# A change to a kernel

A Trainium2 kernel in raw Bass. Each change is traced through the code before it is run; then its result is given, and at the end why.

## The inputs

From the reference program:

~~~python
D_MODEL = 1024
BATCH = 1
SEQ = 512
DEPTH = 1
DEC_BATCH = 8
DEC_SEQ = 4
PAST_LEN = 512
PAGE_SIZE = 128
MIX_WIDTH = D_MODEL
HG_HEADS = 4
HG_DIM = (MIX_WIDTH // 2) // HG_HEADS
HG_WIDTH = HG_HEADS * HG_DIM
HG_CHUNK = 32
MB_HEADS = 8
MB_DIM = (MIX_WIDTH - HG_WIDTH) // MB_HEADS
MB_WIDTH = MB_HEADS * MB_DIM
MB_BLOCK = 256
MB_TOPK = 3
MB_QBLK = 64
IN_WIDTHS = (HG_WIDTH, HG_WIDTH, HG_WIDTH, HG_WIDTH, MB_WIDTH, MB_WIDTH, MB_WIDTH)
IN_PROJ = sum(IN_WIDTHS)
MEM_LEN = 256
XA_HEADS = 4
XA_DIM = D_MODEL // XA_HEADS
N_GROUPS = 4
EXP_PER_GROUP = 8
N_EXPERTS = N_GROUPS * EXP_PER_GROUP
EXP_TOPK = 2
D_EXPERT = D_MODEL
MOE_BLK = 128
RMS_EPS = 1e-6
kernel_name = 'hymba_hgrn2_moba_hmoe_step'
~~~

The reference program's inputs, by name, type and shape:

~~~text
x_prompt: float32 [1, 512, 1024]
x_sample: float32 [8, 4, 1024]
state_hgrn: float32 [1, 8, 4, 128, 128]
cache_moba_k: float32 [1, 40, 128, 8, 64]
cache_moba_v: float32 [1, 40, 128, 8, 64]
cache_mem_k: float32 [1, 8, 256, 4, 256]
cache_mem_v: float32 [1, 8, 256, 4, 256]
page_table: int32 [8, 4]
mem_prompt: float32 [1, 256, 1024]
g_mix: float32 [1, 1024]
w_in: float32 [1, 1024, 3584]
hg_lb: float32 [2, 512]
hg_norm: float32 [1, 128]
w_out: float32 [1, 1024, 1024]
g_cross: float32 [1, 1024]
g_mem: float32 [1, 1024]
w_xq: float32 [1, 1024, 1024]
w_xk: float32 [1, 1024, 1024]
w_xv: float32 [1, 1024, 1024]
w_xo: float32 [1, 1024, 1024]
g_ffn: float32 [1, 1024]
w_grp: float32 [1, 1024, 4]
b_grp: float32 [1, 4]
w_exp: float32 [1, 1024, 32]
b_exp: float32 [1, 32]
w1: float32 [1, 32, 1024, 1024]
w3: float32 [1, 32, 1024, 1024]
w2: float32 [1, 32, 1024, 1024]
g_final: float32 [1024]
~~~

## The kernel

This version passes the check below. Parts that the changes do not touch are left out, as marked.

~~~python
from contextlib import ExitStack
import numpy as np
import concourse.bass as bass
from concourse import mybir
F32 = mybir.dt.float32
U32 = mybir.dt.uint32
I32 = mybir.dt.int32
ACT = mybir.ActivationFunctionType
ALU = mybir.AluOpType
AX = mybir.AxisListType.X
P = 128
D = 1024
# ... lines 13 to 16 left out
NS = NB * NQ
# ... lines 18 to 28 left out
NE = NG * EPG
# ... lines 30 to 93 left out
def plan_jobs():
# ... lines 95 to 115 left out
    all_of("V", "hq")
    add("A", "mq", "rows")
    all_of("A", "mq")
    all_of("A", "mkT")
    weights_inside(0)
    all_of("A", "mv")
    weights_inside(1)
    all_of("V", "hg", [0, 1, 2, 3])
    weights_inside(2)
    all_of("V", "hg", [4])
    all_of("A", "hi")
    weights_inside(3)
    all_of("A", "kdn", range(HG))
    add("A", "kds")
    def mem_job(n, i):
        add("AV"[i], "mem", n, i)
    turned("memT", TILES[:MT])
    for p in range(MB // 2 + 1):
        if p:
            for g in (2 * p - 2, 2 * p - 1):
                for k in range(NT):
                    add("A", "PT", g, k)
            add("A", "OT", p - 1)
        if p < MB // 2:
            for i in range(NT):
                for h in (2 * p, 2 * p + 1):
                    add("V", "S", h, i)
            mem_job(p, 0)
            all_of("V", "U", range(4 * p, 4 * p + 4))
            if p == 2:
                for c in range(4):
                    add("AV"[c % 2], "memKT", c)
            mem_job(p, 1)
            add("A", "o", p)
    def keys_turned(what, b, engines="AVAV"):
        for c in range(4):
            add(engines[c], what, b, c)
    keys_turned("KT", 0, "AAAA")
    keys_turned("KT", 1)
    add("A", "o", NT)
    all_of("A", "hgT", range(NT))
    all_of("V", "Us", range(8))
    add("V", "x1", 0, 0)
    keys_turned("KT", 2)
    add("V", "x1", 0, 1)
    add("A", "hgT", NT)
    keys_turned("KT", 3)
    add("V", "Sn", 0)
    add("V", "x1", 0, 2)
    keys_turned("KT", 4)
    add("A", "Pt", 0)
    add("V", "Ptn", 0)
    keys_turned("KT", 5)
    add("A", "Os", 0)
    add("V", "x1", 0, 3)
    keys_turned("KT", 6)
    add("V", "OsT", 0)
    keys_turned("KT", 7)
    add("V", "Sn", 1)
    add("V", "x1", 1, 0)
    add("A", "Pt", 1)
    add("V", "Ptn", 1)
    add("V", "x1", 1, 1)
    add("A", "Os", 1)
    turned("h2T", [(0, 0)])
    add("V", "OsT", 1)
    add("V", "x1", 1, 2)
    turned("h2T", [(1, 0)])
    add("V", "x1", 0, NT)
    add("V", "x1", 1, 3)
    turned("h2T", [(2, 0)])
    add("V", "x1", 1, NT)
    turned("h2T", [(3, 0)])
    def first_half(what, samples):
        for i, _ in TILES:
            add("V", what, 0, i)
            if i == 0:
                for name in samples:
                    add("V", *name)
    add("A", "xq", 0, 0)
    add("V", "xq", 0, 1)
    turned("h2T", [(NT, 0)])
    add("A", "xq", 0, 2)
    add("A", "xq", 0, "rows")
    add("V", "xq", 0, 3)
    add("A", "xq", 0, 4)
    add("A", "xq", 1, "rows")
    for c in range(5):
        add("AV"[c % 2], "xq", 1, c)
    for what, h in CROSS_ORDER:
        for n in range(2):
            add("V" if what == "XPT" else "A", what, h, n)
    for b in range(4):
        keys_turned("XKT", b)
    keys_turned("XKT", 4)
# ... lines 211 to 213 left out
    keys_turned("XKT", 5)
    add("V", "XOsT", 0, 0)
    add("V", "XOsT", 0, 1)
    for b in range(6, 8):
        keys_turned("XKT", b)
# ... lines 219 to 233 left out
class Banks:
    def __init__(self, nc, psum, sem):
        self.psum = psum
# ... lines 237 to 244 left out
        self.filled = sem("psum_filled")
        self.emptied = {"A": sem("act_emptied"), "V": sem("dve_emptied")}
    def bank(self, *name):
        return self.psum[BANKS[self.number[name] % RING]]
    def wait_filled(self, eng, *name):
        eng.wait_ge(self.filled, self.number[name] + 1)
# ... lines 251 to 270 left out
def step_kernel(nc, a):
    with ExitStack() as ctx:
# ... lines 273 to 283 left out
        ident = sb("ident", [P, P])
# ... lines 285 to 291 left out
        before = sb("before", [P, P])
# ... lines 293 to 302 left out
        nt = sb("nt", [P, 4, 27])
        hss = sb("hss", [P, 5, HG])
        hy0 = sb("hy0", [P, 5, HG])
        hnt = nt[:, :, 0:5 * HG].rearrange("p k (i h) -> p k i h", h=HG)
# ... lines 307 to 314 left out
        psum_t = ctx.enter_context(nc.psum_tensor("psum", [P, 8, 512], F32))
        psum = [psum_t[:, n, :] for n in range(8)]
# ... lines 317 to 435 left out
        J = Banks(nc, psum, sem)
# ... lines 437 to 459 left out
        qx_done = sem("qx_done")
# ... lines 461 to 463 left out
        xr_new = sem("xr_new")
# ... lines 465 to 471 left out
        late_sel_made, late_sum_full, late_sum_free = (sem(f"late_{n}") for n in ("selections_made", "sums_full", "sums_free"))
# ... lines 473 to 488 left out
        CONSTS = [(ident, "c_ident"), (maskd, "c_maskd"), (masko, "c_masko"), (masks, "c_masks"),
# ... lines 490 to 533 left out
                src = a[pool_name][0][bass.ds(pages[b][j], 1)].rearrange("a r h d -> (a r) (h d)")
                eng.dma_start(dst[:, j, :], src).then_inc(s, 16)
        @block.sync
        def _(sp):
            for i in range(NT):
                sp.dma_start(xr[:, i, :], x_rows[:, i, :]).then_inc(x_in[i], 16)
                if i == 0:
                    sp.dma_start(gain[:, :], a["g_mix"].to_broadcast([P, D])).then_inc(gain0_in, 16)
            sp.dma_start(xr[0:NS, NT, :], x_samp).then_inc(x_in[NT], 16)
            def weights(tag):
                n = WPOS[tag]
                name, col, _ = WBLOCKS[n]
                if n >= 2:
                    J.wait_filled(sp, *last[WBLOCKS[n - 2][2]])
                src = a[name][0].rearrange("(k p) n -> p k n", p=P)[:, :, 512 * col:512 * (col + 1)]
                if tag == "mk":
                    sp.dma_start(wslot[n % 2][:, 0:KC // 2, :], src[:, 0:KC // 2, :]).then_inc(w_first_in, 16)
                    sp.dma_start(wslot[n % 2][:, KC // 2:, :], src[:, KC // 2:, :]).then_inc(w_in[n % 2], 16)
                    return
                sp.dma_start(wslot[n % 2], src).then_inc(w_in[n % 2], 16)
            def value_pages(*batches):
                for b in batches:
                    load_pages(sp, pages, vbuf[b % 4], "cache_moba_v", b, v_in)
            def mem_values(batches):
                for b in batches:
                    sp.dma_start(xvbuf[b % 4], a["cache_mem_v"][0][b].rearrange("(m p) h d -> p m (h d)", p=P))\
                        .then_inc(xv_in, 16)
            def key_pages(b):
                load_pages(sp, pages, kbuf[b % 3], "cache_moba_k", b, k_in[b % 3])
            for tag in ("mk", "hf", "hq", "mq", "mv", "hg", "hi", "xk0", "xk1"):
                weights(tag)
            pages = [[sp.value_load(a["page_table"][b:b + 1, j:j + 1], min_val=0, max_val=NPHYS - 1)
                      for j in range(NPG)] for b in range(NB)]
            for tag in ("xv0", "xv1", "o0"):
                weights(tag)
            J.wait_filled(sp, "U", NCH - 1)
            key_pages(0)
            sp.wait_ge(qx_done, 1)
            J.wait_filled(sp, "S", MB - 1, NT - 1)
            key_pages(1)
            J.wait_filled(sp, "OT", 3)
            sp.wait_ge(out_mv, 32)
            key_pages(2)
            sp.wait_ge(s0_in, 16)
            value_pages(3)
            sp.wait_ge(out_memk[1], 16)
            value_pages(2)
            J.wait_filled(sp, "KT", 0, 3)
            key_pages(3)
            J.wait_filled(sp, "KT", 1, 3)
            key_pages(4)
            J.wait_filled(sp, "hgT", NT - 1)
            value_pages(0, 1)
            for b in (5, 6, 7):
                J.wait_filled(sp, "KT", b - 3, 3)
                key_pages(b)
                if b == 6:
                    weights("o1")
            J.wait_filled(sp, "Os", 0)
            value_pages(4, 5, 6, 7)
            J.wait_filled(sp, "Os", 1)
            weights("xq0")
            mem_values(range(3))
            for tag in ("xq1", "xo0", "xo1"):
                weights(tag)
            J.wait_filled(sp, "XS", XH - 1, 1)
            mem_values(range(3, 4))
            J.wait_filled(sp, "XOs", 0, 1)
            mem_values(range(4, 8))
            J.wait_filled(sp, "XOs", 1, 1)
            for r in range(2, 6):
                sp.dma_start(moe_place(r + 2), moe_chunk(r, int(r < 4))).then_inc(wm_in[r + 2], 16)
            sp.wait_ge(out_mv, 32)
            sp.wait_ge(out_memv, 16)
            for n in range(2):
                sp.dma_start(pairs_of_rows[2][n], moe_chunk(2, 0)[:, 2 * n:2 * n + 2, :]).then_inc(first_in[2], 16)
            J.wait_filled(sp, "XOsT", 1, 1)
            sp.dma_start(moe_place(3), moe_chunk(1, 1)).then_inc(wm_in[3], 16)
            def slot_of(half):
                J.wait_filled(sp, *last[f"xo{half}"])
                r = WPOS[f"xo{half}"] % 2
                sp.dma_start(moe_place(r), moe_chunk(r, 0)).then_inc(wm_in[r], 16)
            def behind_output(i):
                J.wait_filled(sp, "x2", 1, i)
                sp.dma_start(first_row(3, i), moe_chunk(3, 0)[:, i, :]).then_inc(first_in[3], 16)
            slot_of(0)
            for i in range(NT):
                if i == NT - 1:
                    slot_of(1)
                behind_output(i)
            J.wait_filled(sp, "logit", LAST_HALF[-1])
            sp.wait_ge(xg_in, 16)
            sp.dma_start(moe_place(2), moe_chunk(0, 1)).then_inc(wm_in[2], 16)
# ... lines 627 to 753 left out
        def _(act):
# ... lines 755 to 930 left out
                if p:
                    pair_out(p - 1)
                pair_probs(p)
                mem_evac(p, 0)
                if p in (1, 2):
                    keys_out(p - 1)
                if p == 2:
                    for c in (0, 2):
                        evac(memkT[:, 2 * c:2 * c + 2, :], "memKT", c, view=lambda s: s.rearrange("p (k t) -> p k t", k=2))
                head_squares(p)
            J.wait_emptied(act, "U", NCH - 1)
            act.dma_start(a["hg_prompt"][0, 0].rearrange("h k v -> k h v"), state[:, NCH % 6, :, :]).then_inc(out_s, 16)
            pair_out(MB // 2 - 1)
            J.wait_emptied(act, "o", NT - 1)
            act.activation(hy0[:, 0:NT, :], hss[:, 0:NT, :], ACT.Abs_reciprocal_sqrt, scale=1.0 / HD, bias=EPS).then_inc(o_root, 1)
            J.wait_emptied(act, "mem", 2, 1)
            J.wait_emptied(act, "mem", 3, 1)
            act.dma_start(a["xv_prompt"][0, 0].rearrange("(i p) h d -> p i (h d)", p=P), memv).then_inc(out_memv, 16)
            def keys_turned(b):
                if b >= 2:
                    act.wait_ge(sc_full, b // 2)
                for c in (range(4) if b == 0 else (0, 2)):
                    evac(kT[b % 2][:, c, :], "KT", b, c)
            def sample_exps(g):
                act.wait_ge(ss_max, g + 1)
                act.activation(sx, sx, ACT.Exp, bias=stat[:, 1, 0:1], accum_out=stat[:, 2, 0:1]).then_inc(ss_exp, 1)
            def sample_probs(g):
                if g:
                    J.wait_filled(act, "Os", g - 1)
                evac(ptS, "Pt", g, view=lambda s: s.rearrange("p (j n) -> p j n", j=NPG))
            def sample_out(g):
                if g:
                    J.wait_filled(act, "OsT", g - 1)
                evac(osb, "Os", g)
            keys_turned(0)
            keys_turned(1)
            head_squares(NT)
            J.wait_emptied(act, "o", NT)
            act.activation(hy0[:, NT, 0:1], hss[:, NT, 0:1], ACT.Abs_reciprocal_sqrt, scale=1.0 / HD, bias=EPS).then_inc(o_root, 1)
            for i in range(NT):
                turn_heads(i)
            keys_turned(2)
            turn_heads(NT)
            keys_turned(3)
            sample_exps(0)
            keys_turned(4)
            sample_probs(0)
            keys_turned(5)
            sample_out(0)
            keys_turned(6)
            keys_turned(7)
            sample_exps(1)
            sample_probs(1)
            def cross_norm_root(n):
                i = X1_HALF[n]
                J.wait_emptied(act, "x1", 1, i)
                norm_root(7 + n, xr[0:rows(i), i, :], hnx[n % 2][0:rows(i), :])
            cross_norm_root(0)
            cross_norm_root(1)
            sample_out(1)
            for n in range(2, 5):
                turned("h2T", X1_HALF[n - 2])
                J.wait_filled(act, "h2T", X1_HALF[n - 2], 1)
                cross_norm_root(n)
            turned("h2T", X1_HALF[3])
            def scaled_q(half, c):
                J.wait_filled(act, "xq", half, c)
                s = J.bank("xq", half, c)
                if c < 4:
                    ins = act.activation(qT[:, 4 * half + c, 0:SEQ], s, ACT.Copy, scale=XD ** -0.5)
                else:
                    ins = act.activation(qT[:, 4 * half:4 * half + 4, SEQ:TOK],
                                         s[:, 0:128].rearrange("p (c t) -> p c t", c=4), ACT.Copy, scale=XD ** -0.5)
                J.empties(ins, "xq", half, c)
            scaled_q(0, 0)
            turned("h2T", NT)
            scaled_q(0, 2)
            sample_rows("xq", 0)
            scaled_q(0, 4)
            sample_rows("xq", 1)
            for c in (0, 2, 4):
                scaled_q(1, c)
            def cross_exps(h):
                for i2 in range(2):
                    act.wait_ge(xs_max, 2 * h + i2 + 1)
                    s = J.bank("XS", h, i2)
# ... lines 1017 to 1039 left out
            def mem_exps(g):
                act.wait_ge(xs_max, 2 * XH + g + 1)
                act.activation(xsx, psum[6][:, 0:MEM], ACT.Exp, bias=stat[:, 1, 0:1], accum_out=stat[:, 2, 0:1])\
# ... lines 1043 to 1063 left out
            for n, i in enumerate(LAST_HALF):
# ... lines 1065 to 1074 left out
                st.did(act.activation(row, x, ACT.Copy, scale=nt[0:rows(i), 2, y]))
# ... lines 1076 to 1080 left out
            def rows_turned(j):
                act.wait_ge(xt_full, j + 1)
                for k in range(4):
                    ins = act.activation(xT[:, 4 + k, :], psum[1][:, P * k:P * (k + 1)], ACT.Copy, scale=gcol[:, 1, 4 + k:5 + k])
                ins.then_inc(xt_free, 1)
            def gate_exp(j, c):
# ... lines 1087 to 1090 left out
                act.activation(he[u], psum[2 + 2 * u], ACT.Exp, scale=-1.0).then_inc(up_exp, 1)
            def down(j, c, late=False):
                u = c % 2
                act.wait_ge(ht_full, 2 * j + (c + 1))
                act.activation(heT[u].rearrange("p c t -> p (c t)"), psum[6], ACT.Copy).then_inc(ht_free, 1)
                act.wait_ge(down_used, 4 * j + 2 * (c + 1))
                last = isinstance(j, int) and 2 * j + c == NE - 1
                act.activation((late_ys if late or last else ys)[u], psum[7], ACT.Copy).then_inc(y_free, 1)
# ... lines 1099 to 1118 left out
            def last_roots(first, new):
                for n, (i, _) in enumerate(LAST_SUMS):
                    act.wait_ge(xr_new, new(n))
                    rstd_root(first + n, xr[0:rows(i), i, :], D, yout[i][0:rows(i), :])
            act.activation(nt[0:1, 3, 20:21], ss[0:1, 0:1], ACT.Abs_reciprocal_sqrt)
# ... lines 1124 to 1141 left out
        def _(dve):
# ... lines 1143 to 1155 left out
            def norm_scale(n, src, out):
                r = src.shape[0]
                dve.wait_ge(rooted, n + 1)
                y = refined(y0[0:r, n:n + 1], ss[0:r, n:n + 1], D, [nt[0:r, k, n:n + 1] for k in range(3)], 1)
# ... lines 1160 to 1270 left out
            def sample_queries_apart():
# ... lines 1272 to 1278 left out
                ins.then_inc(qx_done, 1)
# ... lines 1280 to 1324 left out
            def sample_heads_normed():
                dve.wait_ge(o_root, 2)
                y = refined(hy0[:, NT, 0:1], hss[:, NT, 0:1], HD, [hnt[:, k, NT, 0:1] for k in range(3)], 1)
                dve.tensor_scalar(ghs, ghs, y, None, ALU.mult).then_inc(heads_done, 1)
# ... lines 1329 to 1390 left out
            def keys_turned(b):
                if b >= 2:
                    dve.wait_ge(sc_full, b // 2)
                for c in (1, 3):
                    evac(kT[b % 2][:, c, :], "KT", b, c)
            def sample_probs(g):
# ... lines 1397 to 1399 left out
                dve.tensor_tensor(sx[:, 0:PAST], sbias[:, 0:PAST], psum[6], ALU.add).then_inc(sc_free, 1)
                J.wait_filled(dve, "Sn", g)
                J.empties(dve.tensor_tensor(sx[:, PAST:], sbias[:, PAST + NS * g:PAST + NS * (g + 1)],
                                            J.bank("Sn", g)[:, 0:NS], ALU.add), "Sn", g)
                J.wait_emptied(dve, "Sn", g)
                dve.wait_ge(sc_free, g + 1)
                softmax_stats(sx, 0, ss_max)
                probs(sx, 0, ss_exp, g + 1, ss_prob)
            def new_probs_turned(g):
                if g:
                    J.wait_filled(dve, "Os", g - 1)
                evac(ptn[0:NS, :].rearrange("p (b m) -> p b m", b=4), "Ptn", g,
                     view=lambda s: s[0:NS, 0:P].rearrange("p (m b) -> p b m", b=4))
            def out_turned(g):
                J.wait_filled(dve, "OsT", g)
                s = J.bank("OsT", g).rearrange("p (c b m) -> p c b m", c=4, b=4)
                for h in range(MB):
                    rr = slice(64 * (h % 2), 64 * (h % 2) + 64)
                    ins = dve.tensor_copy(mixT[rr, 4 + h // 2, SEQ + 16 * g:SEQ + 16 * (g + 1)]
                                          .rearrange("p (b t) -> p b t", b=4), s[rr, h // 2, :, NQ * h:NQ * (h + 1)])
                J.empties(ins, "OsT", g)
            def add_rows(tag, half, i):
                J.wait_filled(dve, tag, half, i)
                x = xr[0:rows(i), i, 512 * half:512 * (half + 1)]
                if i < NT:
                    ins = dve.tensor_tensor(x, x, J.bank(tag, half, i), ALU.add)
                else:
                    for n in range(4):
                        c = slice(P * n, P * (n + 1))
                        ins = dve.tensor_tensor(x[:, c], x[:, c], J.bank(tag, half, i)[NS * n:NS * (n + 1), 0:P], ALU.add)
                J.empties(ins, tag, half, i)
            def first_half(what, meanwhile):
                for i, _ in TILES:
                    add_rows(what, 0, i)
                    if i == 0:
                        meanwhile()
            def cross_norm(n):
                i = X1_HALF[n]
                norm_scale(7 + n, xr[0:rows(i), i, :], hnx[n % 2][0:rows(i), :])
            keys_turned(1)
# ... lines 1440 to 1450 stand in the diff
            add_rows("x1", 0, 2)
            keys_turned(4)
            new_probs_turned(0)
            keys_turned(5)
            add_rows("x1", 0, 3)
            keys_turned(6)
            out_turned(0)
            keys_turned(7)
            sample_probs(1)
            add_rows("x1", 1, 0)
            new_probs_turned(1)
            add_rows("x1", 1, 1)
            dve.wait_ge(gain_in, 32)
            cross_norm(0)
            turned("h2T", 0)
            cross_norm(1)
            out_turned(1)
            add_rows("x1", 1, 2)
            turned("h2T", 1)
            cross_norm(2)
            add_rows("x1", 0, NT)
            add_rows("x1", 1, 3)
            turned("h2T", 2)
            cross_norm(3)
            add_rows("x1", 1, NT)
            turned("h2T", 3)
            cross_norm(4)
            for half in range(2):
                for c in (1, 3):
                    J.wait_filled(dve, "xq", half, c)
                    J.empties(dve.tensor_scalar(qT[:, 4 * half + c, 0:SEQ], J.bank("xq", half, c), XD ** -0.5, None,
                                                ALU.mult), "xq", half, c)
                    if half == 0 and c == 1:
                        turned("h2T", NT)
            def cross_stats(h):
                for i2 in range(2):
                    J.wait_filled(dve, "XS", h, i2)
                    if h >= 2:
                        J.wait_filled(dve, "XPT", h - 2, MT - 1)
                    softmax_stats(J.bank("XS", h, i2).rearrange("p (u m) -> p u m", u=2), 2 * i2 + 4 * (h % 2), xs_max, 2)
# ... lines 1491 to 1520 left out
            ins.then_inc(qx_done, 1)
# ... lines 1522 to 1526 left out
            def mem_probs(g):
# ... lines 1528 to 1530 left out
                softmax_stats(psum[6][:, 0:MEM], 0, xs_max)
# ... lines 1532 to 1563 left out
            def row_scale(n):
# ... lines 1565 to 1567 left out
                root, mean, tmp = y0[0:r, y], ss[0:r, y], [nt[0:r, k, y] for k in range(3)]
# ... lines 1569 to 1572 left out
            def experts_picked(n):
# ... lines 1574 to 1577 left out
                J.empties(dve.scalar_tensor_tensor(out=lg[0:r, :], in0=J.bank("logit", i)[0:r, 0:40],
                                                   scalar=nt[0:r, 2, 12 + n:13 + n], in1=R["bias"][0:r, :],
# ... lines 1580 to 1640 left out
            dve.tensor_scalar(table[:, 0:NE // 2], psum[6][:, 0:NE // 2], float(NONE), None, ALU.add).then_inc(routed, 1)
# ... lines 1642 to 1688 left out
            def slots_kept():
                dve.wait_ge(slots_tabled, 1)
                s = psum[7]
# ... lines 1692 to 1726 left out
            def rows_turned(j):
                dve.wait_ge(xt_full, j + 1)
                dve.tensor_tensor(xT[:, 0:4, :], psum[0].rearrange("p (k t) -> p k t", k=4),
                                  gcol[:, 1, 0:4].unsqueeze(2).to_broadcast([P, 4, P]), ALU.mult).then_inc(xt_free, 1)
            def gated_product(j, c):
# ... lines 1732 to 1738 left out
                dve.tensor_tensor(he[u], he[u], psum[2 + 2 * u], ALU.mult).then_inc(dve_moe, 1)
# ... lines 1740 to 1742 left out
                dve.tensor_tensor(h2[u], he[u], psum[3 + 2 * u], ALU.mult).then_inc(up_free, 1)
            def pair(j):
                gated_product(j, 0)
                sums_added(j, sum_full, sum_free, 5)
                rows_turned(j + 1)
                gated_product(j, 1)
                selections(j, sel, sel_made)
            rows_turned(0)
            gates_made()
            slots_kept()
            gated_product(0, 0)
            rows_turned(1)
            gated_product(0, 1)
            selections(0, sel, sel_made)
            with dve.Fori(1, NE // 2 - 1) as j:
                pair(j)
            n_ov = dve.value_load(ovi[0:1, 0:1], min_val=0, max_val=XBLK)
            j = NE // 2 - 1
            sums_added(j, sum_full, sum_free, 5)
            gated_product(j, 0)
            gated_product(j, 1)
            selections(j, [sel[0], late_sel[1]], sel_made)
            dve.wait_ge(gain_in, 48)
            dve.wait_ge(sum_free, 5 * (NE // 2 - 1))
            def last_sum_added(n):
                i, bank = LAST_SUMS[n]
                dve.wait_ge(sum_full, 5 * (NE // 2 - 1) + n + 1)
                (rows_added(i, bank) if i < NT else sample_rows_added(bank)).then_inc(xr_new, 1)
            def last_scaled(first, n):
                i = LAST_SUMS[n][0]
                norm_scale(first + n, xr[0:rows(i), i, :], yout[i][0:rows(i), :])
            last_sum_added(0)
            for n in range(5):
                if n < 4:
                    last_sum_added(n + 1)
                dve.wait_ge(xr_new, n + 1)
                last_scaled(17, n)
            with dve.If(n_ov > 0):
                with dve.Fori(NE // 2, NBLK // 2) as j:
                    with dve.If(2 * j - NE < n_ov):
                        rows_turned(j)
                        gated_product(j, 0)
# ... lines 1785 to 1793 stand in the diff
        def _(pe):
            def turn(what, i, n, ready, rows_src=None):
                r = rows(i)
                pe.wait_ge(normed, ready)
                src = hn[n % 2] if rows_src is None else rows_src
                for half in range(2):
                    J.wait_free(pe, what, i, half)
                    s = J.bank(what, i, half)
                    for k in range(4):
                        ins = pe.transpose(s[:, P * k:P * k + r], src[0:r, P * (4 * half + k):P * (4 * half + k + 1)],
                                           ident[0:r, 0:r])
                    J.fills(ins, what, i, half)
            def weights(tag):
                n = WPOS[tag]
                pe.wait_ge(w_in[n % 2], 16 * (n // 2 + 1))
                return wslot[n % 2]
            def rows_at(lhs, i):
                return oT_tiles[i] if lhs is oT else lhs[:, :, tok(i)]
            def quarters(s, i, w, lhs):
                for k in range(KC):
                    for n in range(4):
                        ins = pe.matmul(s[NS * n:NS * (n + 1), 0:P], rows_at(lhs, i)[:, k, :], w[:, k, P * n:P * (n + 1)],
                                        start=(k == 0), stop=(k == KC - 1), skip_group_check=True)
                return ins
            def features_out(what, *key, chunks=range(5), rows_at=0):
                w = weights(what if not key else f"xq{key[0]}")
                for c in chunks:
                    if c == rows_at:
                        J.wait_free(pe, what, *key, "rows")
                        J.fills(quarters(J.bank(what, *key, "rows"), NT, w, hT), what, *key, "rows")
                    J.wait_free(pe, what, *key, c)
                    s = J.bank(what, *key, c)
                    if c < 4:
                        for k in range(KC):
                            ins = pe.matmul(s, w[:, k, P * c:P * (c + 1)], hT[:, k, 0:SEQ], start=(k == 0), stop=(k == KC - 1))
                    else:
                        J.wait_emptied(pe, what, *key, "rows")
                        ins = pe.transpose(s[:, 0:P], srows[:, :], ident[:, :])
                    J.fills(ins, what, *key, c)
            def rows_of(name, i, w, lhs, inside={}):
# ... lines 1834 to 1880 left out
            for c in range(5):
                J.wait_free(pe, "mkT", c)
                s = J.bank("mkT", c)
                for n in range(4):
                    if c < 4:
                        ins = pe.transpose(s[:, P * n:P * (n + 1)], mkn[:, n, P * c:P * (c + 1)], ident[:, :])
                    else:
                        ins = pe.transpose(s[:, NS * n:NS * (n + 1)], mkn[0:NS, NT, P * n:P * (n + 1)], ident[0:NS, 0:NS])
# ... lines 1889 to 1903 left out
            for h in range(HG):
                J.wait_free(pe, "kdn", h)
                for i in range(NT):
                    ins = pe.transpose(J.bank("kdn", h)[:, tok(i)], fk[:, h, tok(i)], ident[:, :])
                J.fills(ins, "kdn", h)
            J.wait_free(pe, "kds")
            for h in range(HG):
                ins = pe.matmul(J.bank("kds")[NS * h:NS * (h + 1), 0:P], fk[:, h, SEQ:TOK], ident[:, :], start=True, stop=True,
                                skip_group_check=True)
            J.fills(ins, "kds")
            def turn_heads(i):
                pe.wait_ge(heads_done, i + 1)
                J.wait_free(pe, "hgT", i)
                if i == NT:
                    J.fills(pe.transpose(J.bank("hgT", i)[:, 0:P], ghs, ident[:, :]), "hgT", i)
                    return
                for h in range(HG):
                    ins = pe.transpose(J.bank("hgT", i)[:, P * h:P * (h + 1)], gh[:, i, HD * h:HD * (h + 1)], ident[:, :])
# ... lines 1922 to 1929 left out
            def mem_keys_turned_all():
                for c in range(4):
                    J.wait_free(pe, "memKT", c)
                    for m in range(4):
                        k, i = 2 * c + m // 2, m % 2
                        ins = pe.transpose(J.bank("memKT", c)[:, P * m:P * (m + 1)],
                                           memk[k // 4][:, i, P * (k % 4):P * (k % 4 + 1)], ident[:, :])
# ... lines 1937 to 1956 left out
            def probs_turned_of(g):
                for k in range(NT):
                    J.wait_free(pe, "PT", g, k)
                    for i in range(k, NT):
                        pe.wait_ge(s_prob, 2 * NT * (g // 2) + 2 * i + g % 2 + 1)
                        ins = pe.transpose(J.bank("PT", g, k)[:, P * (i - k):P * (i - k + 1)],
                                           pb[g % 2][i][:, P * k:P * (k + 1)], ident[:, :])
# ... lines 1964 to 2029 left out
            def keys_turned(b):
                pe.wait_ge(k_in[b % 3], 16 * NPG * (b // 3 + 1))
                for c in range(4):
                    J.wait_free(pe, "KT", b, c)
                    for j in range(NPG):
                        ins = pe.transpose(J.bank("KT", b, c)[:, P * j:P * (j + 1)], kbuf[b % 3][:, j, P * c:P * (c + 1)],
                                           ident[:, :])
                    J.fills(ins, "KT", b, c)
            def scores(b0):
                if b0 == 4:
                    pe.wait_ge(sc_free, 1)
                J.wait_emptied(pe, "KT", b0 + 1, 2)
                J.wait_emptied(pe, "KT", b0 + 1, 3)
                for b in (b0, b0 + 1):
                    for c in range(4):
                        ins = pe.matmul(psum[6][32 * c:32 * c + 32, :], qxm[:, c, b, :], kT[b % 2][:, c, :],
                                        start=(b % 4 == 0), stop=(b % 4 == 3), skip_group_check=True)
                ins.then_inc(sc_full, 1)
            def new_scores(g):
                J.wait_free(pe, "Sn", g)
                for b in range(4 * g, 4 * g + 4):
                    for c in range(4):
                        ins = pe.matmul(J.bank("Sn", g)[32 * c:32 * c + 32, 0:NS], qxm[:, c, b, :], mkT[:, c, SEQ:TOK],
                                        start=(b % 4 == 0), stop=(b % 4 == 3), skip_group_check=True)
                J.fills(ins, "Sn", g)
            def probs_turned(g):
                pe.wait_ge(ss_prob, g + 1)
                J.wait_free(pe, "Pt", g)
                for j in range(NPG):
                    ins = pe.transpose(J.bank("Pt", g)[:, P * j:P * (j + 1)], sx[:, P * j:P * (j + 1)], ident[:, :])
                J.fills(ins, "Pt", g)
                J.wait_free(pe, "Ptn", g)
                ins = pe.transpose(J.bank("Ptn", g)[0:NS, 0:P], sx[:, PAST:], ident[:, :])
                J.fills(ins, "Ptn", g)
            def sample_out(g):
                J.wait_free(pe, "Os", g)
                J.wait_emptied(pe, "Pt", g)
                J.wait_emptied(pe, "Ptn", g)
                pe.wait_ge(v_in, 16 * NPG * 4 * (g + 1))
                turned = ptS.rearrange("p j (m b) -> p j b m", b=4)
                s = J.bank("Os", g)
                ins = pe.matmul(s, ptn[0:NS, :], mvs[0:NS, :], start=True, stop=True, skip_group_check=True)
                for j in range(NPG):
                    for b in range(4):
                        ins = pe.matmul(s[32 * b:32 * b + 32, :], turned[:, j, b], vbuf[b][:, j, :],
                                        start=False, stop=True, skip_group_check=True)
                J.fills(ins, "Os", g)
            def out_turned(g):
                J.wait_free(pe, "OsT", g)
                J.wait_emptied(pe, "Os", g)
                for c in range(4):
                    ins = pe.transpose(J.bank("OsT", g)[:, P * c:P * (c + 1)], osb[:, P * c:P * (c + 1)], ident[:, :])
                J.fills(ins, "OsT", g)
            def rows_summed(half, i):
                rows_of(("x1", half, i), i, weights(f"o{half}"), mixT)
            def cross_turn(n):
                turn("h2T", X1_HALF[n], 7 + n, 8 + n, hnx[n % 2])
            keys_turned(0)
            keys_turned(1)
            sample_heads_out()
            for i in range(NT):
                turn_heads(i)
            sample_states(range(8))
            J.wait_emptied(pe, "OT", NT - 1)
            J.wait_emptied(pe, "hgT", NT - 1)
            rows_summed(0, 0)
            keys_turned(2)
            pe.wait_ge(qx_done, 1)
            scores(0)
            rows_summed(0, 1)
            turn_heads(NT)
            keys_turned(3)
            scores(2)
            new_scores(0)
            rows_summed(0, 2)
            keys_turned(4)
            probs_turned(0)
            keys_turned(5)
            sample_out(0)
            rows_summed(0, 3)
            keys_turned(6)
            out_turned(0)
            scores(4)
            keys_turned(7)
            scores(6)
            new_scores(1)
            rows_summed(1, 0)
            probs_turned(1)
            rows_summed(1, 1)
            sample_out(1)
            cross_turn(0)
            out_turned(1)
            rows_summed(1, 2)
            cross_turn(1)
            J.wait_emptied(pe, "hgT", NT)
            J.wait_emptied(pe, "OsT", 1)
            rows_summed(0, NT)
            rows_summed(1, 3)
            cross_turn(2)
            rows_summed(1, NT)
            cross_turn(3)
            def first_half(what, wtag, lhs, meanwhile, samples):
                w = weights(f"{wtag}0")
                for i, _ in TILES:
                    if i == NT:
                        J.wait_emptied(pe, *samples)
                    rows_of((what, 0, i), i, w, lhs)
                    if i == 0:
                        meanwhile()
            J.wait_emptied(pe, "h2T", NT - 1, 0)
            J.wait_emptied(pe, "h2T", NT - 1, 1)
            features_out("xq", 0, chunks=(0, 1), rows_at=None)
            cross_turn(4)
            features_out("xq", 0, chunks=(2,), rows_at=None)
            J.wait_emptied(pe, "h2T", NT, 0)
# ... lines 2145 to 2159 left out
            def cross_probs_turned(h):
                for k in range(MT):
                    J.wait_free(pe, "XPT", h, k)
                    pe.wait_ge(xs_prob, NT * (h + 1))
                    for i in range(NT):
                        ins = pe.transpose(J.bank("XPT", h, k)[:, tok(i)], xp[h % 2][:, i, P * k:P * (k + 1)], ident[:, :])
# ... lines 2166 to 2186 left out
            def mem_keys_turned(b):
                pe.wait_ge(xk_in[b % 3], 16 * (b // 3 + 1))
                for c in range(4):
                    J.wait_free(pe, "XKT", b, c)
                    for n in range(4):
                        k, i = 2 * c + n // 2, n % 2
                        ins = pe.transpose(J.bank("XKT", b, c)[:, P * n:P * (n + 1)], xkbuf[b % 3][:, i, P * k:P * (k + 1)], ident[:, :])
                    J.fills(ins, "XKT", b, c)
            def mem_scores(b0):
# ... lines 2196 to 2201 left out
                for b in (b0, b0 + 1):
                    for u in range(2):
                        for h in range(XH):
                            ins = pe.matmul(psum[6][32 * h:32 * h + 32, 0:MEM], qxx[:, 2 * h + u, b, :], xkT[b % 2][:, 2 * h + u, :],
                                            start=(b % 4 == 0 and u == 0), stop=(b % 4 == 3 and u == 1), skip_group_check=True)
                ins.then_inc(sc_full, 1)
            def mem_probs_turned(g):
                pe.wait_ge(xs_prob, NT * XH + g + 1)
                J.wait_free(pe, "XPt", g)
                for j in range(MT):
                    ins = pe.transpose(J.bank("XPt", g)[:, P * j:P * (j + 1)], xsx[:, P * j:P * (j + 1)], ident[:, :])
# ... lines 2213 to 2225 left out
            def mem_out_turned(g):
                for half in range(2):
                    J.wait_free(pe, "XOsT", g, half)
                    J.wait_emptied(pe, "XOs", g, half)
                    for c in range(4):
                        ins = pe.transpose(J.bank("XOsT", g, half)[:, P * c:P * (c + 1)], xosb[:, half, P * c:P * (c + 1)],
                                           ident[:, :])
# ... lines 2233 to 2236 left out
            pe.wait_ge(qx_done, 2)
# ... lines 2238 to 2251 left out
            def stream_turned(n):
# ... lines 2253 to 2255 left out
                for half in range(2):
                    J.wait_free(pe, "h3T", i, half)
                    s = J.bank("h3T", i, half)
                    for k in range(4):
                        ins = pe.transpose(s[:, P * k:P * k + r], xr[0:r, i, P * (4 * half + k):P * (4 * half + k + 1)],
                                           ident[0:r, 0:r])
# ... lines 2262 to 2286 left out
            def into_table(n):
                r = rows(LAST_HALF[n])
                pe.wait_ge(placed, n + 1)
                for k in range(2):
                    for u in range(2):
                        ins = pe.matmul(psum[6][CAP * u:CAP * (u + 1), 0:NE // 2], ohr[0:r, n, k, :],
# ... lines 2293 to 2319 left out
            def rows_turned(j):
                pe.wait_ge(xg_in, 16 * j + 16)
                for k in range(KC):
                    ins = pe.transpose(psum[k // 4][:, P * (k % 4):P * (k % 4 + 1)], every_fourth(xg, k), ident[:, :])
                ins.then_inc(xt_full, 1)
            def up(b, at, c, inside={}, late=False):
# ... lines 2326 to 2330 left out
                for q in range(2):
                    for m in range(2):
# ... lines 2333 to 2344 left out
                        for kk in range(4):
                            k = 4 * q + kk
                            for half in range(2):
                                ins = pe.matmul(psum[2 + 2 * u + m][CAP * half:CAP * (half + 1), :],
# ... lines 2349 to 2355 left out
            def sums(i, bank, src, of, experts=(0, 1), start=0, stop=1):
                for e in experts:
                    for half in range(2):
                        rr = slice(CAP * half, CAP * (half + 1))
                        if i < NT:
                            ins = pe.matmul(psum[bank + half], of[e][rr, P * i:P * (i + 1)], src[e][rr, :],
                                            start=(e == start), stop=(e == stop), skip_group_check=True)
                            continue
                        for c in range(4):
                            ins = pe.matmul(psum[bank + half][NS * c:NS * (c + 1), 0:P], of[e][rr, SEQ:TOK], src[e][rr, P * c:P * (c + 1)],
# ... lines 2366 to 2379 left out
            def down(b, at, c, late=False):
# ... lines 2381 to 2385 left out
                for n in range(4):
                    ins = pe.transpose(psum[6][:, P * n:P * (n + 1)], every_fourth(h2[u], n), ident[:, :])
# ... lines 2388 to 2391 left out
                for q in range(2):
# ... lines 2393 to 2397 left out
                    for kk in range(4):
# ... lines 2399 to 2403 left out
                        for half in range(2):
                            ins = pe.matmul(psum[7][CAP * half:CAP * (half + 1), :],
# ... lines 2406 to 2418 left out
            def slot_tables():
                ohr = rt["ohr"].rearrange("p (k i n) -> p k i n", k=2, i=5)
                for name, ready, at in (("ohb", slots_placed, 0), ("oha", slots_gated, 64)):
                    ohs = rt[name].rearrange("p (k i n) -> p k i n", k=2, i=5)
                    pe.wait_ge(ready, 1)
                    for k in range(2):
                        for i, r in TILES:
                            for half in range(2):
                                ins = pe.matmul(psum[7][CAP * half:CAP * (half + 1), at:at + NBLK], ohr[0:r, k, i, :], ohs[0:r, k, i, :],
# ... lines 2428 to 2434 left out
            pe.wait_ge(slots_read, 1)
            down(-1, 1, 0)
            with pe.Fori(1, NE // 2 - 2, 2) as b:
                for at in range(2):
                    pair(b, at)
            j = NE // 2 - 1
            pe.wait_ge(ov_routed, 1)
            n_ov = pe.value_load(ovi[0:1, 0:1], min_val=0, max_val=XBLK)
            up(j, 0, 0, pieces(j, (0,)))
            pe.wait_ge(sum_free, 5 * j)
            down(j, 0, -1)
            up(j, 0, 1)
            down(j, 0, 0)
            down(j, 0, 1)
            last_ys, last_sel = [ys[1], ys[0], late_ys[1]], [sel[1], sel[0], late_sel[1]]
            def last_sums(n, experts):
                i, bank = LAST_SUMS[n]
                return sums(i, bank, last_ys, last_sel, experts, 0, 2)
            pe.wait_ge(sel_made, NE)
            pe.wait_ge(y_free, NE - 1)
            last_sums(0, (0, 1))
            last_sums(1, (0, 1))
            pe.wait_ge(y_free, NE)
            for n in range(5):
                if n == 4:
                    pe.wait_ge(xr_new, 1)
                last_sums(n, (2,) if n < 2 else (0, 1, 2)).then_inc(sum_full, 1)
            with pe.If(n_ov > 0):
                pe.wait_ge(xr_new, 5)
                with pe.Fori(NE // 2, NBLK // 2) as j:
                    with pe.If(2 * j - NE < n_ov):
                        rows_turned(j)
                        for u in range(2):
                            up(j, 0, u, late=True)
                            down(j, 0, u, late=True)
                        pe.wait_ge(late_sel_made, 2 * j - (NE - 2))
                        pe.wait_ge(y_free, 2 * j + 2)
                        for n, (i, bank) in enumerate(PIECES):
                            if n in DRAINED:
# ... lines 2474 to 2479 stand in the diff
def kernel(**inputs):
    import concourse.bacc as bacc
    from concourse.bass_utils import run_bass_kernel_spmd
    nc = bacc.Bacc("TRN2", target_bir_lowering=False, num_devices=1)
    arrays = {name: np.ascontiguousarray(inputs[name]) for name in INS}
    arrays["g_final"] = arrays["g_final"].reshape(1, D)
    arrays.update(constants())
    aps = {name: nc.dram_tensor(name, x.shape, mybir.dt.from_np(x.dtype), kind="ExternalInput").ap()
           for name, x in arrays.items()}
    for name, shape in OUTS:
        aps[name] = nc.dram_tensor(name, shape, F32, kind="ExternalOutput").ap()
    step_kernel(nc, aps)
    r = run_bass_kernel_spmd(nc, [arrays], core_ids=[0])
    return tuple(r.results[0][name] for name, _ in OUTS)
~~~

## The check

Each version is built for the chip and then run in the instruction-level simulator with its race detector on. The run must end, and the outputs must be finite and agree with the reference within bounds. A version can fail by a data race, a semaphore race, a deadlock, NaN or inf, wrong values, a read of memory that it has not written, or a refusal by the build. The simulator fills memory that was never written with NaN and refuses most reads of bytes that still belong to an earlier tile.

## Change 1, to the kernel above

~~~diff
--- before.py
+++ after.py
@@ -1440,11 +1440,11 @@
             gate_applied(NT)
             for n in range(8):
                 sample_states(n)
+            keys_turned(2)
+            sample_heads_normed()
             dve.wait_ge(xr_in[0], 16)
             add_rows("x1", 0, 0)
-            keys_turned(2)
             add_rows("x1", 0, 1)
-            sample_heads_normed()
             keys_turned(3)
             sample_probs(0)
             dve.wait_ge(xr_in[1], 32)
@@ -1785,9 +1785,6 @@
                         gated_product(j, 1)
                         selections(j, late_sel, late_sel_made)
                         sums_added(j, late_sum_full, late_sum_free, 5 * (NE // 2))
-                        dve.wait_ge(late_sum_free, 5 * j - 5 * (NE // 2 - 1))
-                        dve.tensor_copy(nt[0:1, 3, 21:22], nt[0:1, 3, 20:21])
-                dve.tensor_copy(nt[0:1, 3, 21:22], nt[0:1, 3, 20:21]).then_inc(xr_new, 1)
                 for n in range(5):
                     last_scaled(22, n)
         @block.tensor
@@ -2474,6 +2471,7 @@
                                 pe.wait_ge(late_sum_free, 5 * j - 5 * (NE // 2) + DRAINED[n])
                             sums(i, bank, late_ys, late_sel).then_inc(late_sum_full, 1)
                         pe.wait_ge(late_sum_free, 5 * j - 5 * (NE // 2 - 1))
+                pe.transpose(psum[0][0:NS, 0:NS], ident[0:NS, 0:NS], ident[0:NS, 0:NS]).then_inc(xr_new, 1)
 INS = ["x_prompt", "x_sample", "state_hgrn", "cache_moba_k", "cache_moba_v", "cache_mem_k", "cache_mem_v", "page_table",
        "mem_prompt", "g_mix", "w_in", "hg_lb", "hg_norm", "w_out", "g_cross", "g_mem", "w_xq", "w_xk", "w_xv", "w_xo",
        "g_ffn", "w_grp", "b_grp", "w_exp", "b_exp", "w1", "w3", "w2", "g_final"]
~~~

### Trace

1. Hunks in order.
- DVE, line 1440: `keys_turned(2)` and `sample_heads_normed()` move ahead of `dve.wait_ge(xr_in[0], 16)` and `add_rows("x1", 0, 0)`. Touched: ring PSUM banks, `dve_emptied`, `heads_done`, `kT[0]`, `ghs`, `xr`.
- DVE, line 1785: the per-trip `late_sum_free` wait, its copy, and the final copy incrementing `xr_new` are removed.
- PE, line 2474: a 16x16 transpose of `ident` into `psum[0][0:NS, 0:NS]` is added, incrementing `xr_new`.
- `plan_jobs` is unchanged.

2. Job numbering for hunk 1. The plan adds `add("V", "x1", 0, 0)`, then `keys_turned("KT", 2)` with engines "AVAV", then `add("V", "x1", 0, 1)`, `add("A", "hgT", NT)` and `keys_turned("KT", 3)`. Call x1(0,0) job N. KT(2,0..3) are N+1..N+4, x1(0,1) is N+5, hgT(4) is N+6, and KT(3,0..3) are N+7..N+10. Among V jobs, if x1(0,0) is the k-th, KT(2,1) is k+1, KT(2,3) is k+2 and x1(0,1) is k+3.

3. How is a freed bank recognised? `bank` returns `self.psum[BANKS[self.number[name] % RING]]`, and there is one counter per engine: `self.emptied = {"A": sem("act_emptied"), "V": sem("dve_emptied")}`. The bodies of `wait_free` and `empties` are left out. With one semaphore per engine, a wait for a particular V job is naturally a count of V jobs in plan order. Before the change, DVE's order x1(0,0), KT(2,1), KT(2,3), x1(0,1) matched the plan.

4. After the change DVE empties KT(2,1), KT(2,3), x1(0,0), x1(0,1). The count k, which stands for x1(0,0), is now reached by KT(2,1); k+1 is reached by KT(2,3). Only k+2 shows that x1(0,0) has been read.

5. Does a deadlock come first? PE issues `rows_summed(0, 0)`, `keys_turned(2)`, `scores(0)`, `rows_summed(0, 1)`, `turn_heads(NT)`, `keys_turned(3)`. KT(2,3) is N+4; with a ring of at least five it needs no bank from job N. `psum[6]` holds the scores, so the ring has at most seven banks. Its exact value is left out, but DVE's early wait for KT(2) can be met for 5, 6 or 7. `sample_heads_normed` waits `o_root` 2, which ACT issues after o(NT), before its `turn_heads`. No cycle appears.

6. Who reuses x1(0,0)'s bank? With RING 7 it is KT(3,0); with 6, hgT(4); with 5, x1(0,1). Each asks for V count k. PE also meets `heads_done` in `turn_heads(NT)`, but its increment in `sample_heads_normed` now precedes `add_rows("x1", 0, 0)`; before the change it followed both adds. `k_in[0]` for batch 3 comes from pages loaded once KT(0,3) is filled, so it does not order the add.

7. So PE can write that bank while `dve.tensor_tensor(x, x, J.bank(tag, half, i), ALU.add)` still has to read x1(0,0). DVE may even be held at `xr_in[0]`. The Trainium skill's PSUM page says TensorE writing and VectorE reading one bank and quadrant together is a collision that hardware does not arbitrate. Here no semaphore separates the two; the overwrite could also give wrong sums.

8. Could another PE wait cover the add? `scores(0)` waits KT(1,2) and KT(1,3), whose counts precede k. `scores(2)` waits KT(3,3), but comes after the KT(3,0) write. Neither covers it.

9. Hunks 2 and 3: is `xr_new` still reached, and after the last add? Under `n_ov > 0`, trip j=16 satisfies 0 < n_ov. PE waits `late_sum_free >= 5*16 - 75 = 5`, that is, every late addition of the trip; a middle trip j=17 asks 10, and each later taken trip five more. PE has waited `xr_new` 5 beforehand, so its increment makes 6, ordered after DVE's five. The transpose is fp32 SBUF to fp32 PSUM, 16 by 16, legal on PE. Earlier `psum[0]` sums are drained by the same count, and the `rows_turned` read is ordered by the expert's progress.

10. The removed DVE wait guarded reads of `xr` by `last_scaled(22, n)`. Its `norm_scale` waits `rooted`, which ACT raises after `xr_new`; that chain runs through PE and `late_sum_free`, so these hunks close on the printed lines.

11. The leading fault is the bank of x1(0,0), released by KT(2,1)'s increment and then rewritten by PE with no order against DVE's add. The omitted `empties` could contain an order check that refuses this at build; no printed line shows one. The forecast is a data race, with wrong values as its consequence.

Verdict before the run: it fails with a data race (chance of passing: 5 in 100).

### Result

The version failed with a data race.

~~~text
PsumBankConflict: PSUM bank conflict (core 0): DVE READ(psum) and the earlier PE WRITE(psum) both use PSUM bank 2, partitions 0-31, and nothing orders them: the earlier instruction is PE instruction #1257 and engine DVE is only synchronized with PE instructions through #1244.
Prior Instruction I-5668 :  PE Matmult out=[dt.float32@psum_set+1408:[[4096, 128], [1, 128]]] in=[dt.float32@ident_set:[[128, 128], [1, 128]], dt.float32@r_h_set+1536:[[4352, 128], [1, 128]]] start_tensor_calc=True stop_tensor_calc=True is_transpose=True tile_size=(128, 128) tile_position=(0, 0)  update:S[psum_filled]++1
Current Instruction I-3013 : DVE TensorTensor wait:S[psum_filled]>=192 out=[dt.float32@r_x_set:[[5120, 128], [1, 512]]] in=[dt.float32@r_x_set:[[5120, 128], [1, 512]], dt.float32@psum_set+1024:[[4096, 128], [1, 512]]] op=AluOpType.add  update:S[dve_emptied]++1
~~~

## Trying a fix

Steps 4, 6 and 7 already found this fault. The message's DVE add waits for `psum_filled` 192 and reads bank 2; its `psum_set+1408` is column 384 of that bank, matching `KT(3,0)`, seven jobs later. A repair must make plan and PE order follow DVE's new order.

~~~diff
--- before.py
+++ after.py
@@ -156,6 +156,6 @@
     all_of("A", "hgT", range(NT))
     all_of("V", "Us", range(8))
+    keys_turned("KT", 2)
     add("V", "x1", 0, 0)
-    keys_turned("KT", 2)
     add("V", "x1", 0, 1)
     add("A", "hgT", NT)
@@ -2090,6 +2090,6 @@
             J.wait_emptied(pe, "OT", NT - 1)
             J.wait_emptied(pe, "hgT", NT - 1)
+            keys_turned(2)
             rows_summed(0, 0)
-            keys_turned(2)
             pe.wait_ge(qx_done, 1)
             scores(0)
~~~

DVE's count for `x1(0,0)` now follows both `KT(2)` counts in plan and execution, while PE's fill count stays in plan order. With seven banks, `KT(3,0)` reuses `KT(2,0)`, and `Sn(0)` reuses the add's bank. DVE's `KT(2)` copies wait for `scores(0)`; five pending jobs fit the ring, so no deadlock appears. The remaining risk is an ordering in left-out code, or a fault in the late `xr_new` hunks that the first failure hid. Chance of passing: 85 in 100.

The patched version passed the check.

The run confirms that the patched order has no reported conflict and that no deadlock or wrong value follows; it was not run on a chip. The patch cures the fault, since the bank's count again includes the add. It gives up the sums of x1(0,0) ahead of the KT(2) transposes: they now also wait for `k_in[2]`. "A repair must" is too strong: putting DVE's add of `x1(0,0)` back ahead of its `keys_turned(2)` would also make the counts match the plan. "seven jobs later" follows from the printed plan, but "With seven banks" infers the left-out `RING` from the message. The reading of the counts also rests on the left-out bodies of `wait_free` and `empties`. The late `xr_new` hunks were in the passing version, but they stand under `n_ov > 0`, so the pass tests them only if that branch ran.

## Why change 1 failed

The rule comes from the code: `emptied` has one counter per engine, so a count names a job only while that engine empties its jobs in plan order. In the kernel before the change DVE kept that order, and `heads_done`, which PE awaits in `turn_heads(NT)`, was raised after both adds.

The result on a chip can be spoiled. The PSUM page says such a collision is not arbitrated and corrupts data, and the transposes can overwrite unread sums.

The trace in hindsight. The forecast was right. Step 4 decided it by mapping counts to jobs; step 6 added that `heads_done` had moved ahead of the add. Step 8 has one slip: "KT(1,2) and KT(1,3), whose counts precede k". With "AVAV", KT(1,2) belongs to ACT, so its count sits in `act_emptied` and does not compare with k; only KT(1,3) is a DVE count. The conclusion stands. Steps 1 and 9 also give a size that is likely wrong: `NS = NB * NQ` is likely 8 samples of 4 tokens (`DEC_BATCH`, `DEC_SEQ`; the lines of `NB` and `NQ` are left out), which makes the added transpose 32 by 32, not 16 by 16; nothing in the argument depends on it.

Steps 3 to 6 rested on left-out bodies of `wait_free` and `empties` and on `RING`; the message fits a ring of 7 and KT(3,0). Step 11's doubt about a build refusal is settled: the race detector reported the fault. Step 9 used the left-out body of `sums_added`, and step 10 left-out `rooted` and `new` lines; the patched version keeps those hunks and passes the check, which tests them only if the branch `n_ov > 0` ran.

To carry over. When a change moves a bank-emptying call on an engine whose jobs share one counter, compare that engine's new order with the plan order job by job, and check whether a semaphore moved with it used to hold the producer back.
